# A change to a kernel

A Trainium2 kernel in raw Bass. Each change is traced through the code before it is run; then its result is given, and at the end why.

## The inputs

From the reference program:

~~~python
D_MODEL = 2048
BATCH = 1
SEQ = 512
DEPTH = 1
DEC_BATCH = 8
DEC_SEQ = 1
PAST_LEN = 4096
PAGE_SIZE = 128
N_GROUPS = 4
G_WIDTH = D_MODEL // N_GROUPS
A_CONV = 3
RET_HEADS = 4
RET_DK = G_WIDTH // RET_HEADS
RET_DV = G_WIDTH // RET_HEADS
RET_CHUNK = 128
ROPE_BASE = 10000.0
RWKV_HEAD = 64
RWKV_HEADS = G_WIDTH // RWKV_HEAD
W_LORA = 64
A_LORA = 64
G_LORA = 128
SHIFT_W = 3 * G_WIDTH + W_LORA + A_LORA + G_LORA
RWKV_GN_EPS = 64e-5
D_CONV = 31
N_MEM = 256
XA_HEADS = 4
XA_HD = D_MODEL // XA_HEADS
D_FF = 4 * D_MODEL
A_COLS = 3 * G_WIDTH
B_COLS = 4 * G_WIDTH
C_COLS = SHIFT_W
D_COLS = 2 * G_WIDTH
P_IN = A_COLS + B_COLS + C_COLS + D_COLS
EPS = 1e-6
kernel_name = 'hybrid_parallel_groups_decoder_step'
~~~

The reference program's inputs, by name, type and shape:

~~~text
x_prompt: float32 [1, 512, 2048]
x_sample: float32 [8, 1, 2048]
mem_prompt: float32 [1, 256, 2048]
state_conv_a: float32 [1, 8, 2, 512]
state_ret: float32 [1, 8, 4, 128, 128]
state_shift: float32 [1, 8, 1792]
state_wkv: float32 [1, 8, 8, 64, 64]
state_conv_d: float32 [1, 8, 30, 512]
cache_mem_k: float32 [1, 8, 256, 4, 512]
cache_mem_v: float32 [1, 8, 256, 4, 512]
g_mix: float32 [1, 2048]
w_in: float32 [1, 2048, 6400]
conv_a_w: float32 [1, 3, 512]
mu_c: float32 [1, 1792]
w0: float32 [1, 512]
w2: float32 [1, 64, 512]
a0: float32 [1, 512]
a2: float32 [1, 64, 512]
g2: float32 [1, 128, 512]
k_k: float32 [1, 512]
k_a: float32 [1, 512]
r_k: float32 [1, 512]
lnx_g: float32 [1, 512]
lnx_b: float32 [1, 512]
conv_d_w: float32 [1, 31, 512]
conv_d_b: float32 [1, 512]
ln_d_g: float32 [1, 512]
ln_d_b: float32 [1, 512]
w_out: float32 [1, 2048, 2048]
g_xa: float32 [1, 2048]
g_mem: float32 [1, 2048]
wq_x: float32 [1, 2048, 2048]
wk_x: float32 [1, 2048, 2048]
wv_x: float32 [1, 2048, 2048]
wo_x: float32 [1, 2048, 2048]
g_mlp: float32 [1, 2048]
w_up: float32 [1, 2048, 8192]
w_down: float32 [1, 8192, 2048]
g_final: float32 [2048]
~~~

## The kernel

This version passes the check below. Parts that the changes do not touch are left out, as marked.

~~~python
from contextlib import ExitStack
import numpy as np
import concourse.bass as bass
from concourse import mybir
F32 = mybir.dt.float32
F32R = mybir.dt.float32r
ACT = mybir.ActivationFunctionType
ALU = mybir.AluOpType
AX = mybir.AxisListType.X
P = 128
DM = 2048
KT = DM // P
NP = 512
NS = 8
T = NP + NS
H2 = T // 2
NM = 256
G = 512
GT = G // P
UK = 8
RING = 4
NA_T, NB_T, NC_T, ND_T = 12, 16, 14, 8
IN_T = NA_T + NB_T + NC_T + ND_T
# ... lines 24 to 29 left out
U_Q = U_OUT + 2 * KT
U_O = U_Q + 2 * KT
# ... lines 32 to 35 left out
RC = 128
# ... lines 37 to 90 left out
CST = {}
# ... lines 92 to 96 left out
W_COLS = 38400
OFF_X = 2 * KT * T
OFF_RSTD = OFF_X + KT * T
OFF_ACC = OFF_RSTD + T
OFF_SQ = OFF_ACC + T
OFF_STG = OFF_SQ + 2 * T
OFF_MISC = OFF_STG + 2 * T
OFF_Y = W_COLS - KT * T
XA_SCALE = float(512) ** -0.5
# ... lines 106 to 108 left out
        self.eng, self.sem, self.n, self.base = eng, sem, 0, 0
    def done(self, ins):
        self.n += 1
        ins.then_inc(self.sem, 1)
        self.eng.wait_ge(self.sem, self.base + self.n)
    def tell(self, ins, sem, value):
        ins.then_inc(sem, 1)
        self.eng.wait_ge(sem, value)
def program(nc, A, O):
    ctx = ExitStack()
    with ctx:
        sems = {}
        def S(name):
            if name not in sems:
                sems[name] = ctx.enter_context(nc.semaphore(name))
            return sems[name]
        def at(kind, name):
            parts = ("mem", "x", "o", "m", "f") if kind in ("sq", "acc") else ("mem", "x", "y", "o", "a", "m")
            return parts.index(name) * (KT + (kind == "acc"))
# ... lines 128 to 130 left out
        hi = sb("hi", [P, RING, UK * P], F32R)
        lo = sb("lo", [P, RING, UK * P], F32R)
        prm = sb("prm", [P, PRM_W])
        ident, ones, swap, blk, eye2 = (sb(n, [P, CST[n][1]]) for n in ("ident", "ones", "swap", "blk", "eye2"))
        m_lt, m_le, m_lv, notfirst, epst = (sb(n, [P, CST[n][1]]) for n in ("m_lt", "m_le", "m_lv", "notfirst", "eps"))
        with nc.sbuf_tensor("work", [P, W_COLS], F32) as work:
            pass
        xh = sb("xh", [P, KT, T], F32R)
        xl = sb("xl", [P, KT, T], F32R)
        sb("between", [P, OFF_Y - 2 * KT * T])
        with nc.sbuf_tensor("uh", [P, FT, T], F32R) as uh, nc.sbuf_tensor("ul", [P, FT, T], F32R) as ul:
            pass
        mh = sb("mh", [P, KT, NM], F32R)
        ml = sb("ml", [P, KT, NM], F32R)
        sb("after", [P, 2 * FT * T - 2 * KT * NM])
# ... lines 146 to 151 stand in the diff
            v = work[:, off:off + n]
            if len(dims) == 2:
                v = v.rearrange("p (a b) -> p a b", a=dims[0])
            if len(dims) == 3:
                v = v.rearrange("p (a b c) -> p a b c", a=dims[0], b=dims[1])
            if len(dims) == 4:
                v = v.rearrange("p (a b c d) -> p a b c d", a=dims[0], b=dims[1], c=dims[2])
            return v
# ... lines 160 to 162 left out
        X = wk(OFF_X, KT, T)
# ... lines 164 to 167 left out
        sq = wk(OFF_SQ, 2, T)
        stg = wk(OFF_STG, 2, T)
        Y = wk(OFF_Y, KT, T)
        def halves(ap):
            return ap.rearrange("p (h t) -> p h t", h=2)
# ... lines 173 to 176 left out
        def gphalf(par):
            return gp[:, par, :, 0:H2]
# ... lines 179 to 225 stand in the diff
        d_in = wk(0, 2 * GT, T)
        d_up = wk(4160, GT, TAPS - 1 + NP)
# ... lines 228 to 246 left out
        def d_dve(dve, lane):
# ... lines 248 to 255 left out
            for k in range(TAPS):
                for j in range(GT):
                    x, c = d_up[:, j, k:k + NP], d_c[:, j, 0:NP]
                    w = prm[:, w0 + j * TAPS + k:w0 + j * TAPS + k + 1]
                    if k == 0:
                        ins = nc.vector.tensor_scalar(c, x, w, pr("conv_d_b", j), ALU.mult, ALU.add)
                    else:
                        dve.wait_ge(lane.sem, first + (k - 1) * GT + j + 1)
                        ins = nc.vector.scalar_tensor_tensor(out=c, in0=x, scalar=w, in1=c, op0=ALU.mult, op1=ALU.add)
                    ins.then_inc(lane.sem, 1)
                    lane.n += 1
            for j in range(GT):
                w = prm[:, w0 + j * TAPS:w0 + (j + 1) * TAPS]
                for b in range(NS):
                    ins = nc.vector.tensor_tensor(d_w[:, j, b, :], d_us[:, j, b, :], w, ALU.mult)
                    ins.then_inc(lane.sem, 1)
                    lane.n += 1
            dve.wait_ge(lane.sem, lane.n)
            lane.done(nc.vector.tensor_reduce(d_c[:, :, NP:], d_w, AX, ALU.add))
            for j in range(GT):
# ... lines 276 to 282 stand in the diff
                if j < GT - 1:
                    lane.done(ins)
            lane.tell(ins, S("d_z"), 1)
# ... lines 286 to 321 left out
        b_o = wk(24272, GT, T)
# ... lines 323 to 407 left out
        def b_dve(dve, lane):
# ... lines 409 to 432 left out
            for c in range(nchunk):
                dve.wait_ge(S("b_kv"), c + 1)
                for h in range(GT):
                    if c == 0:
                        ins = nc.vector.tensor_copy(b_s[:, h, :], mp[:, 2, h * P:(h + 1) * P])
                    else:
                        ins = nc.vector.scalar_tensor_tensor(out=b_s[:, h, :], in0=b_s[:, h, :], scalar=gam[h] ** RC,
# ... lines 440 to 448 left out
            for b in range(NS):
                dve.wait_ge(S("b_vb"), b + 1)
                for h in range(GT):
                    nc.vector.scalar_tensor_tensor(out=b_st[:, b, h, :], in0=mp[:, 2 + b % 2, h * P:(h + 1) * P],
# ... lines 453 to 459 stand in the diff
            lane.done(nc.vector.tensor_tensor(b_o, b_o, b_t, ALU.mult))
            lane.tell(nc.vector.tensor_tensor(Y[:, 4:8, :], b_o, b_g, ALU.mult), S("b_done"), 1)
# ... lines 462 to 469 left out
        c_o = wk(24960, GT, T)
# ... lines 471 to 618 left out
        def c_dve(dve, lane):
# ... lines 620 to 676 left out
            for i in range(0, NP // CH):
# ... lines 678 to 729 left out
                V.tensor_copy(c_o[:, :, ts], bank(1, GT, CH)).then_inc(S("c_oc"), 1)
                dve.wait_ge(S("c_new"), i + 1)
                dve.wait_ge(S("c_Hc"), i + 1)
# ... lines 733 to 739 stand in the diff
                lane.tell(V.scalar_tensor_tensor(out=c_a[:, j, :], in0=c_r[:, j, :], scalar=pr("r_k", j), in1=c_k[:, j, :],
                                                 op0=ALU.mult, op1=ALU.mult), S("c_rk"), j + 1)
# ... lines 742 to 764 left out
        def dve_mix(dve, lane):
            d_dve(dve, lane)
            a_dve(dve, lane)
            b_dve(dve, lane)
# ... lines 769 to 929 stand in the diff
            def load(w, n, u, s):
                sp.wait_ge(hi_ready, u - (RING - 1))
                sp.wait_ge(lo_ready, u - (RING - 1))
                sp.dma_start(raw[:, s, :], w[bass.ds(n, 1)].rearrange("a p n -> (a p) n")).then_inc(raw_landed[s], 16)
# ... lines 934 to 939 left out
            for w in range(4 * KT):
                if w == 8:
                    sp.wait_ge(S("xl"), KT + at("xl", "o"))
# ... lines 943 to 954 stand in the diff
                for i in range(0, 2 * FT // RING):
                    for s in range(RING):
                        load(A["w_up"], f * (2 * FT) + i * RING + s, u + i * RING + (U_MLP + s), s)
# ... lines 958 to 967 left out
        def _(pe):
            def product(t, par, units, u, moving, cols, ready=None, base=0, then=None):
                pe.wait_ge(evac, t + 1)
                last_unit = len(units) - 1
                for q, (s, k0) in enumerate(units):
                    pe.wait_ge(lo_ready, u + (q + 1))
                    for kt in range(UK):
                        if ready is not None:
                            pe.wait_ge(ready, base + k0 + kt + 1)
# ... lines 977 to 985 stand in the diff
                        then(q)
            def x_moving(k):
# ... lines 988 to 992 left out
            two = ((0, H2), (H2, T))
# ... lines 994 to 996 left out
            def sum_squares(name, n, cols):
                pe.wait_ge(S("acc"), n + at("acc", name))
# ... lines 999 to 1004 stand in the diff
                gemm_tile("mem", n, 0, U_KV, m_moving, mem)
                if n == 1:
# ... lines 1007 to 1013 stand in the diff
            t0 = 2 * KT + IN_T
            for n in range(KT):
                gemm_tile("y", n, t0, U_OUT)
            for n in range(KT):
# ... lines 1018 to 1028 stand in the diff
                for n in range(FT):
                    s = n % 2
                    product(f * (FT + KT) + (t0 + n), s, ((2 * s, 0), (2 * s + 1, UK)), f * (2 * FT + KT) + (U_MLP + 2 * n),
# ... lines 1032 to 1039 left out
        def _(act):
# ... lines 1041 to 1075 left out
            for k in range(KT):
                if k % 4 == 0:
                    act.wait_ge(S(f"mem_loaded{k // 4}"), 16)
                nc.scalar.activation(mh[:, k, :], Mm[:, k, :], ACT.Copy, scale=pr("g_mem", k)).then_inc(S("xh"), 1)
                if k % 4 == 1:
                    split(0, 0, k // 4)
            for k in range(KT):
                if k >= 2:
# ... lines 1084 to 1089 stand in the diff
                        split(i, u0 + RING, 2 * s)
                        split(i, u0 + RING, 2 * s + 1)
                        act.wait_ge(evac, i * 2 + (t0 + s + 3))
                        act.dma_start(dst(i * 2 + s), stg[:, s, 0:n]).then_inc(S(f"{sem}{s}"), 16)
            for n in range(2 * KT):
                split(n // 2, U_KV + RING, 2 * (n % 2))
                split(n // 2, U_KV + RING, 2 * (n % 2) + 1)
                if n == KT + 6:
# ... lines 1098 to 1103 stand in the diff
                    if n % 4 == 0:
                        act.wait_ge(S(f"x_loaded{n // 4}"), 16)
                    nc.scalar.activation(xh[:, n, :], X[:, n, :], ACT.Copy, scale=pr("g_mix", n)).then_inc(S("xh"), 1)
# ... lines 1107 to 1112 stand in the diff
            squares_and_hi("y", lambda k: Y[:, k, :], T, None, do_sq=False)
            def hi_of_x(k, g):
                nc.scalar.activation(xh[:, k, :], X[:, k, :], ACT.Copy, scale=pr(g, k)).then_inc(S("xh"), 1)
# ... lines 1116 to 1128 left out
            t0 = 2 * KT + IN_T
            residual(t0, U_OUT, "o", "g_xa", U_Q)
            root(3, T, DM, two, rstd)
            def hi_of_y(h):
                act.wait_ge(S("t_out"), HT * (h + 1))
                act.wait_ge(S("s_out"), h + 1)
                for k in range(h * HT, (h + 1) * HT):
                    nc.scalar.activation(xh[:, k, :], Y[:, k, :], ACT.Copy).then_inc(S("xh"), 1)
            for u in range(2 * KT):
                split(u // RING, U_Q + RING, u % RING)
# ... lines 1139 to 1152 stand in the diff
            hid = wk(OFF_MISC, 2, T)
            usq = wk(OFF_SQ, 2, T)
            per = 2 * FT + KT
            def final_square(k):
                act.wait_ge(evac, t0 + (FB - 1) * (FT + KT) + FT + k + 3)
# ... lines 1158 to 1190 left out
        def _(dve):
# ... lines 1192 to 1212 left out
                        nc.vector.tensor_tensor(xl[:, k, 0:n], src(k), xh[:, k, 0:n].bitcast(F32), ALU.subtract).then_inc(S("xl"), 1)
                    if do_sq:
                        accumulate(name, k, n)
            def invert(k, n, r):
                dve.wait_ge(S("root"), k)
                lane.done(nc.vector.reciprocal(r[:, 0:n], r[:, 0:n]))
            def stage_tile(n, t0, u0, cols, scale):
# ... lines 1220 to 1229 stand in the diff
                nc.vector.scalar_tensor_tensor(out=ml[:, k, :], in0=Mm[:, k, :], scalar=pr("g_mem", k), in1=mh[:, k, :].bitcast(F32),
                                               op0=ALU.mult, op1=ALU.subtract).then_inc(S("xl"), 1)
# ... lines 1232 to 1235 left out
            for n in range(2 * KT):
# ... lines 1237 to 1239 left out
                if n < KT:
                    dve.wait_ge(S("xh"), n + 1 + at("xh", "x"))
# ... lines 1242 to 1247 stand in the diff
            dve_mix(dve, lane)
            lows("y", lambda k: Y[:, k, :], T, None, do_sq=False)
            dve.wait_ge(S("x_again"), 16)
            def low_of_x(name, k, g):
                dve.wait_ge(S("xh"), (k + 1) + at("xh", name))
# ... lines 1253 to 1268 left out
            t0 = 2 * KT + IN_T
            residual(U_OUT, "o", "g_xa")
            invert(3, T, rstd)
            def low_of_y(h):
                for k in range(h * HT, (h + 1) * HT):
                    dve.wait_ge(S("xh"), (k + 1) + at("xh", "a"))
                    nc.vector.tensor_tensor(xl[:, k, :], Y[:, k, :], xh[:, k, :].bitcast(F32), ALU.subtract).then_inc(S("xl"), 1)
            for n in range(KT):
                if n >= HT:
# ... lines 1278 to 1291 stand in the diff
            hid = wk(OFF_MISC, 2, T)
            usq = wk(OFF_SQ, 2, T)
            per = 2 * FT + KT
            nc.vector.memset(stg[:, 0, 0:1], 0.0).then_inc(S("ul"), 2)
# ... lines 1296 to 1387 left out
~~~

## The check

Each version is built for the chip and then run in the instruction-level simulator with its race detector on. The run must end, and the outputs must be finite and agree with the reference within bounds. A version can fail by a data race, a semaphore race, a deadlock, NaN or inf, wrong values, a read of memory that it has not written, or a refusal by the build. The simulator fills memory that was never written with NaN and refuses most reads of bytes that still belong to an earlier tile.

## Change 1, to the kernel above

~~~diff
--- before.py
+++ after.py
@@ -146,6 +146,7 @@
         gp = ctx.enter_context(nc.psum_tensor("gp", [P, 2, 2, 512], F32))
         mp = ctx.enter_context(nc.psum_tensor("mp", [P, 4, 512], F32))
         pt = nc.dram_tensor("proj_scratch", [P, IN_T, T], F32, kind="Internal").ap()
+        vt = nc.dram_tensor("v_scratch", [P, 2, DM], F32, kind="Internal").ap()
         xt = nc.dram_tensor("x_scratch", [P, KT, T], F32, kind="Internal").ap()
         def wk(off, *dims):
             n = int(np.prod(dims))
@@ -179,47 +180,51 @@
         raw_landed = [S(f"raw_landed{s}") for s in range(RING)]
         hi_ready, lo_ready, unit_done, evac = S("hi_ready"), S("lo_ready"), S("unit_done"), S("evac")
         two_halves = ((0, H2), (H2, T))
+        NORMS = {"d": 0, "b": 1, "c": 2}
+        PER_NORM = {"src": (1, 1, 1), "mean": (1, GT, GT), "var": (1, GT, GT), "std": (1, GT, GT), "xc": (GT, GT, GT), "sq": (GT, GT, GT)}
+        def base(tag, what):
+            return sum(PER_NORM[what][:NORMS[tag]])
         def norm_pe(pe, tag, lhsT, src, sqt, joint):
-            pe.wait_ge(S(tag + "_src"), 1)
-            mean, var = (0, "_mean", src), (2, "_var", sqt)
+            pe.wait_ge(S("norm_src"), base(tag, "src") + 1)
+            mean, var = (0, "norm_mean", src), (2, "norm_var", sqt)
             steps = [(j, *x) for x in (mean, var) for j in range(GT)] if joint else [(j, *x) for j in range(GT) for x in (mean, var)]
             for j, bank, sem, m in steps:
                 if bank == 0 and not joint and j:
-                    pe.wait_ge(S(tag + "_xc"), j)
+                    pe.wait_ge(S("norm_xc"), base(tag, "xc") + j)
                 if bank == 2:
-                    pe.wait_ge(S(tag + "_sq"), j + 1)
+                    pe.wait_ge(S("norm_sq"), base(tag, "sq") + j + 1)
                     if not joint and j:
-                        pe.wait_ge(S(tag + "_std"), j)
+                        pe.wait_ge(S("norm_std"), base(tag, "std") + j)
                 for h, (c0, c1) in enumerate(two_halves):
                     last = nc.tensor.matmul(mp[:, bank + h, 0:H2], lhsT[:, :], m[:, j, c0:c1],
                                             start=(j == 0 or not joint), stop=(j == GT - 1 or not joint))
                 if not joint or j == GT - 1:
-                    last.then_inc(S(tag + sem), 1)
+                    last.then_inc(S(sem), 1)
         def norm_act(act, tag, src, sqt, n, eps, joint):
             for j in range(GT):
-                act.wait_ge(S(tag + "_xc"), j + 1)
-                nc.scalar.activation(sqt[:, j, :], src[:, j, :], ACT.Square).then_inc(S(tag + "_sq"), 1)
+                act.wait_ge(S("norm_xc"), base(tag, "xc") + j + 1)
+                nc.scalar.activation(sqt[:, j, :], src[:, j, :], ACT.Square).then_inc(S("norm_sq"), 1)
                 if not joint:
-                    act.wait_ge(S(tag + "_var"), j + 1)
+                    act.wait_ge(S("norm_var"), base(tag, "var") + j + 1)
                     nc.scalar.activation(halves(sqt[:, j, :]), mp[:, 2:4, 0:H2], ACT.Sqrt, scale=1.0 / n,
-                                         bias=epst[:, eps:eps + 1]).then_inc(S(tag + "_std"), 1)
+                                         bias=epst[:, eps:eps + 1]).then_inc(S("norm_std"), 1)
             if joint:
-                act.wait_ge(S(tag + "_var"), 1)
+                act.wait_ge(S("norm_var"), base(tag, "var") + 1)
                 nc.scalar.activation(halves(sqt[:, 0, :]), mp[:, 2:4, 0:H2], ACT.Sqrt, scale=1.0 / n,
-                                     bias=epst[:, eps:eps + 1]).then_inc(S(tag + "_std"), 1)
+                                     bias=epst[:, eps:eps + 1]).then_inc(S("norm_std"), 1)
         def norm_dve(dve, lane, tag, src, sqt, n, joint):
             for j in range(GT):
-                dve.wait_ge(S(tag + "_mean"), 1 if joint else j + 1)
+                dve.wait_ge(S("norm_mean"), base(tag, "mean") + (1 if joint else j + 1))
                 nc.vector.scalar_tensor_tensor(out=halves(src[:, j, :]), in0=mp[:, 0:2, 0:H2], scalar=-1.0 / n,
-                                               in1=halves(src[:, j, :]), op0=ALU.mult, op1=ALU.add).then_inc(S(tag + "_xc"), 1)
+                                               in1=halves(src[:, j, :]), op0=ALU.mult, op1=ALU.add).then_inc(S("norm_xc"), 1)
                 if not joint:
-                    dve.wait_ge(S(tag + "_std"), j + 1)
+                    dve.wait_ge(S("norm_std"), base(tag, "std") + j + 1)
                     lane.done(nc.vector.reciprocal(sqt[:, j, :], sqt[:, j, :]))
-                    dve.wait_ge(S(tag + "_xc"), j + 1)
+                    dve.wait_ge(S("norm_xc"), base(tag, "xc") + j + 1)
                     lane.done(nc.vector.tensor_tensor(src[:, j, :], src[:, j, :], sqt[:, j, :], ALU.mult))
             if joint:
-                dve.wait_ge(S(tag + "_std"), 1)
-                dve.wait_ge(S(tag + "_xc"), GT)
+                dve.wait_ge(S("norm_std"), base(tag, "std") + 1)
+                dve.wait_ge(S("norm_xc"), base(tag, "xc") + GT)
                 lane.done(nc.vector.reciprocal(sqt[:, 0, :], sqt[:, 0, :]))
                 for j in range(GT):
                     lane.done(nc.vector.tensor_tensor(src[:, j, :], src[:, j, :], sqt[:, 0, :], ALU.mult))
@@ -276,7 +281,7 @@
                 ins = nc.vector.tensor_scalar(d_c[:, j, NP:], d_c[:, j, NP:], pr("conv_d_b", j), None, ALU.add)
                 if j < GT - 1:
                     lane.done(ins)
-            lane.tell(ins, S("d_src"), 1)
+            lane.tell(ins, S("norm_src"), 1)
             norm_dve(dve, lane, "d", d_c, d_t, G, True)
             for j in range(GT):
                 ins = nc.vector.tensor_scalar(d_c[:, j, :], d_c[:, j, :], pr("ln_d_g", j), pr("ln_d_b", j), ALU.mult, ALU.add)
@@ -453,7 +458,7 @@
                                                    scalar=b_k[:, h, NP + b:NP + b + 1], in1=b_st[:, b, h, :],
                                                    op0=ALU.mult, op1=ALU.add).then_inc(S("b_st_new"), 1)
             dve.wait_ge(S("b_os"), 1)
-            lane.tell(nc.vector.tensor_copy(b_o[:, :, NP:], mp[:, 1, 0:GT * NS].rearrange("p (a b) -> p a b", a=GT)), S("b_src"), 1)
+            lane.tell(nc.vector.tensor_copy(b_o[:, :, NP:], mp[:, 1, 0:GT * NS].rearrange("p (a b) -> p a b", a=GT)), S("norm_src"), 2)
             norm_dve(dve, lane, "b", b_o, b_t, RC, False)
             lane.tell(nc.vector.tensor_copy(b_vs[:, 0, 0:1], b_o[:, 0, 0:1]), S("b_normed"), 1)
             dve.wait_ge(S("b_sig"), 1)
@@ -733,7 +738,7 @@
                 V.tensor_tensor(c_S, bank(2, GT, P), x_H, ALU.add).then_inc(S("c_state"), 1)
             dve.wait_ge(S("c_state"), NP // CH + 1)
             dve.wait_ge(S("c_oc"), NP // CH)
-            lane.tell(V.tensor_copy(work[:, 29608:29609], c_o[:, 0, 0:1]), S("c_src"), 1)
+            lane.tell(V.tensor_copy(work[:, 29608:29609], c_o[:, 0, 0:1]), S("norm_src"), 3)
             norm_dve(dve, lane, "c", c_o, c_t, 64, False)
             for j in range(GT):
                 lane.done(V.tensor_scalar(c_o[:, j, :], c_o[:, j, :], pr("lnx_g", j), pr("lnx_b", j), ALU.mult, ALU.add))
@@ -769,161 +774,189 @@
             c_dve(dve, lane)
         HT = KT // 4
         NT = NP // P
-        k_t = wk(OFF_X, KT, NM)
-        v_n = wk(OFF_X + KT * NM, 2, KT * P)
-        v_t = wk(OFF_ACC, KT, NM)
+        PH = 2 * HT
+        NBUF = 5
+        EV_Q = 2 * KT + IN_T + KT + 2
+        k_h = tuple(wk(OFF_X + 2048 * n, HT, NM) for n in range(2))
+        v_h = tuple(wk(OFF_X + 2048 * n + 1024, 2, HT * P) for n in range(2))
         p_r = wk(OFF_ACC, NT, NM)
         p_t = wk(OFF_ACC, 2, NP)
-        s_kv = tuple(wk(OFF_ACC + 1024 * (n + 1), 1024) for n in range(3))
-        OFF_S = OFF_ACC + 4096
-        p_m = wk(OFF_S, 3, NT)
-        s_s = wk(OFF_S + 12, 2, NS)
-        s_pt = wk(OFF_S + 28, 2, NS)
-        s_m = wk(OFF_S + 44, 4)
-        s_r = wk(OFF_S + 48, NM)
-        EV_Q = 2 * KT + IN_T + KT + 2
-        PH = 2 * HT
-        FINISHED = {3 * PH: 0, 3 * PH + 1: 1, 3 * PH + 6: 2, 4 * PH + 6: 3}
-        def slices_at(step):
-            h, j = step // PH, step % PH
-            if j < 4:
-                return [("k", h, 2 * j), ("k", h, 2 * j + 1)] if h < 4 else []
-            first = (("v", h - 1, 2 * j - 4), ("v", h, 2 * j - 12))[j >= 6]
-            return [(first[0], first[1], first[2] + n) for n in range(2)] if 0 <= first[1] < 4 else []
-        order = {}
-        for step in range(5 * PH):
-            for one in slices_at(step):
-                order[one] = len(order)
-        assert len(order) == 2 * 4 * NS
-        def cache_loads(sp, step):
-            for kind, h, b in slices_at(step):
-                i = order[kind, h, b]
-                if i >= 3:
-                    sp.wait_ge(S("cache_used"), i - 2)
-                else:
-                    sp.wait_ge(S("v_nat"), 8)
-                if kind == "k":
-                    sp.dma_start(s_kv[i % 3], A["cache_k"][b][:, h * 1024:(h + 1) * 1024]).then_inc(S(f"cache_loaded{i % 3}"), 16)
-                else:
-                    sp.dma_start(s_kv[i % 3].rearrange("p (m c) -> p m c", m=2),
-                                 A["cache_v"][b].rearrange("p (m c) -> p m c", m=2)[:, :, h * 512:(h + 1) * 512]).then_inc(S(f"cache_loaded{i % 3}"), 16)
+        q_m = wk(OFF_ACC + 1024, HT, NS, 32)
+        p_s = wk(OFF_ACC + 2048, 2, NS, 32)
+        o_r = wk(OFF_ACC + 2560, HT * P)
+        s_r = wk(OFF_ACC + 3072, NM)
+        p_m = wk(OFF_ACC + 3328, 3, NT)
+        s_m = wk(OFF_ACC + 3340, 4)
+        s_kv = tuple(wk(OFF_X + 4096 + 1024 * n, 4, 256) for n in range(4)) + (wk(OFF_ACC + 3344, 4, 256),)
+        spare = wk(OFF_MISC + T, 2, 2, P)
+        def piece(kind, h, i):
+            return 16 * h + i + 8 * (kind == "v")
+        def cache_load(sp, n):
+            h, i = n // 16, n % 8
+            if n >= NBUF:
+                sp.wait_ge(S("cache_used"), n - NBUF + 1)
+            if n % 16 < 8:
+                bg, d = i // 4, i % 4
+                src = A["cache_k"][4 * bg:4 * bg + 4].rearrange("b p c -> p b c")[:, :, (h * HT + d) * NM:(h * HT + d + 1) * NM]
+            else:
+                ch, bg, m = i // 4, (i // 2) % 2, i % 2
+                c0 = m * DM + h * 512 + ch * 256
+                src = A["cache_v"][4 * bg:4 * bg + 4].rearrange("b p c -> p b c")[:, :, c0:c0 + 256]
+            sp.dma_start(s_kv[n % NBUF], src).then_inc(S(f"cache_loaded{n % NBUF}"), 16)
+        def head_load(sp, h):
+            if h >= 2:
+                sp.wait_ge(S("t_out"), HT * (h - 1))
+            sp.dma_start(k_h[h % 2], O["mem_k"][:, h * HT:(h + 1) * HT, :]).then_inc(S(f"head_loaded{h % 2}"), 16)
+            sp.dma_start(v_h[h % 2], vt[:, :, h * 512:(h + 1) * 512]).then_inc(S(f"head_loaded{h % 2}"), 16)
+        def act_exp(act, h):
+            act.wait_ge(S("t_bias"), h + 1)
+            for t in range(NT):
+                nc.scalar.activation(p_r[:, t, :], mp[:, t // 2, (t % 2) * NM:(t % 2 + 1) * NM], ACT.Exp, scale=XA_SCALE,
+                                     bias=p_m[:, 1, t:t + 1], accum_out=p_m[:, 2, t:t + 1]).then_inc(S("t_exp"), 1)
+        def act_sample_exp(act, h):
+            act.wait_ge(S("s_bias"), h + 1)
+            nc.scalar.activation(s_r, mp[:, 3, 0:NM], ACT.Exp, scale=XA_SCALE, bias=s_m[:, 1:2],
+                                 accum_out=s_m[:, 2:3]).then_inc(S("s_exp"), 1)
         def act_attn(act, step):
             h, j = step // PH, step % PH
-            if j == 0 and h < 4:
-                act.wait_ge(S("t_bias"), h + 1)
+            if j == 0:
+                act_exp(act, h)
+            if j == 3:
+                act_sample_exp(act, h)
+        def pe_scores(pe, h):
+            pe.wait_ge(evac, EV_Q + HT * (h + 1))
+            pe.wait_ge(S(f"head_loaded{h % 2}"), 32 * (h // 2 + 1))
+            if h:
+                pe.wait_ge(S("t_out"), h * HT)
+            for t in range(NT):
+                for d in range(HT):
+                    last = nc.tensor.matmul(mp[:, t // 2, (t % 2) * NM:(t % 2 + 1) * NM], Y[:, h * HT + d, t * P:(t + 1) * P],
+                                            k_h[h % 2][:, d, :], start=(d == 0), stop=(d == HT - 1))
+            last.then_inc(S("t_scores"), 1)
+        def pe_probs(pe, h):
+            pe.wait_ge(S("t_norm"), h + 1)
+            for m in range(2):
                 for t in range(NT):
-                    nc.scalar.activation(p_r[:, t, :], mp[:, t // 2, (t % 2) * NM:(t % 2 + 1) * NM], ACT.Exp, scale=XA_SCALE,
-                                         bias=p_m[:, 1, t:t + 1], accum_out=p_m[:, 2, t:t + 1]).then_inc(S("t_exp"), 1)
-            if j == 4 and h < 4:
-                act.wait_ge(S("s_bias"), h + 1)
-                nc.scalar.activation(s_r[0:NS, :], mp[0:NS, 3, 256:512], ACT.Exp, scale=XA_SCALE, bias=s_m[0:NS, 1:2],
-                                     accum_out=s_m[0:NS, 2:3]).then_inc(S("s_exp"), 1)
-        def pe_values(pe):
-            pe.wait_ge(S("kv_loaded"), 32)
-            for n in range(8):
-                if n >= 4:
-                    pe.wait_ge(S("v_nat"), n - 3)
+                    last = nc.tensor.transpose(mp[:, m, t * P:(t + 1) * P], p_r[:, t, m * P:(m + 1) * P], ident[:, :])
+            last.then_inc(S("t_tr"), 1)
+        def pe_out(pe, h):
+            pe.wait_ge(S("t_pt"), h + 1)
+            for d in range(HT):
+                if d >= 2:
+                    pe.wait_ge(S("t_out"), h * HT + d - 1)
+                for m in range(2):
+                    last = nc.tensor.matmul(mp[:, d % 2, :], v_h[h % 2][:, m, d * P:(d + 1) * P], p_t[:, m, :], start=(m == 0), stop=(m == 1))
+                last.then_inc(S("t_o"), 1)
+        def pe_keys(pe, h, i0, i1):
+            if i0 == 0:
+                pe.wait_ge(S("s_q"), h + 1)
+                if h:
+                    pe.wait_ge(S("s_p"), h)
+            for i in range(i0, i1):
+                n, bg, d = piece("k", h, i), i // 4, i % 4
+                pe.wait_ge(S(f"cache_loaded{n % NBUF}"), 16 * (n // NBUF + 1))
                 for j in range(4):
-                    k = (n % 4) * 4 + j
-                    last = nc.tensor.transpose(mp[:, n % 4, j * P:(j + 1) * P], v_t[:, k, (n // 4) * P:(n // 4 + 1) * P], ident[:, :])
-                last.then_inc(S("v_tr"), 1)
+                    last = nc.tensor.matmul(mp[32 * j:32 * j + 32, 3, 0:NM], q_m[:, d, 4 * bg + j, :], s_kv[n % NBUF][:, j, :],
+                                            start=(i == 0), stop=(i == 7))
+                last.then_inc(S("cache_used"), 1)
+        def pe_sample_probs(pe, h):
+            pe.wait_ge(S("s_norm"), h + 1)
+            for m in range(2):
+                last = nc.tensor.transpose(mp[:, 3, NM + m * P:NM + (m + 1) * P], s_r[:, m * P:(m + 1) * P], ident[:, :])
+            last.then_inc(S("s_tr"), 1)
+        def pe_values(pe, h, i0, i1):
+            if i0 == 0:
+                pe.wait_ge(S("s_p"), h + 1)
+                if h:
+                    pe.wait_ge(S("s_out"), h)
+            for i in range(i0, i1):
+                n, ch, bg, m = piece("v", h, i), i // 4, (i // 2) % 2, i % 2
+                pe.wait_ge(S(f"cache_loaded{n % NBUF}"), 16 * (n // NBUF + 1))
+                for j in range(4):
+                    last = nc.tensor.matmul(mp[32 * j:32 * j + 32, 2, ch * 256:(ch + 1) * 256], p_s[:, m, 4 * bg + j, :], s_kv[n % NBUF][:, j, :],
+                                            start=(i % 4 == 0), stop=(i % 4 == 3))
+                last.then_inc(S("cache_used"), 1)
+        def pe_rows(pe, h):
+            pe.wait_ge(S("s_rows"), h + 1)
+            for d in range(HT):
+                last = nc.tensor.transpose(mp[:, 2, d * P:(d + 1) * P], o_r[:, d * P:(d + 1) * P], ident[:, :])
+            last.then_inc(S("s_back"), 1)
         def pe_attn(pe, step):
             h, j = step // PH, step % PH
-            if j == 0 and h < 4:
-                pe.wait_ge(evac, EV_Q + 4 * (h + 1))
-                pe.wait_ge(S("v_nat"), 8)
+            if j == 0:
                 if h:
-                    pe.wait_ge(S("t_out"), h * HT)
-                for t in range(NT):
-                    for d in range(HT):
-                        last = nc.tensor.matmul(mp[:, t // 2, (t % 2) * NM:(t % 2 + 1) * NM], Y[:, h * HT + d, t * P:(t + 1) * P],
-                                                k_t[:, h * HT + d, :], start=(d == 0), stop=(d == HT - 1))
-                last.then_inc(S("t_scores"), 1)
-            if j == 2 and h < 4:
-                pe.wait_ge(S("t_norm"), h + 1)
-                for m in range(2):
-                    for t in range(NT):
-                        last = nc.tensor.transpose(mp[:, m, t * P:(t + 1) * P], p_r[:, t, m * P:(m + 1) * P], ident[:, :])
-                last.then_inc(S("t_tr"), 1)
-            if j == 3 and h < 4:
-                pe.wait_ge(S("t_pt"), h + 1)
-                for d in range(HT):
-                    if d >= 2:
-                        pe.wait_ge(S("t_out"), h * HT + d - 1)
-                    for m in range(2):
-                        k = h * HT + d
-                        last = nc.tensor.matmul(mp[:, d % 2, :], v_n[:, m, k * P:(k + 1) * P], p_t[:, m, :], start=(m == 0), stop=(m == 1))
-                    last.then_inc(S("t_o"), 1)
-            if j == 4 and h < 4:
-                pe.wait_ge(S("s_sc"), h + 1)
-                for m in range(2):
-                    last = nc.tensor.matmul(mp[0:NS, 3, 256 + m * P:256 + (m + 1) * P], s_s[:, m, :], ident[:, :], start=True, stop=True)
-                last.then_inc(S("s_tr"), 1)
-            if j == 5 and h < 4:
-                pe.wait_ge(S("s_norm"), h + 1)
-                for m in range(2):
-                    last = nc.tensor.matmul(mp[:, 3, 64 + m * NS:64 + (m + 1) * NS], s_r[0:NS, m * P:(m + 1) * P], ident[0:NS, 0:NS], start=True, stop=True)
-                last.then_inc(S("s_trb"), 1)
-            if j == 0 and 1 <= h <= 3 or j == 6 and h < 4:
-                pe.wait_ge(S("s_ptc"), h + (j == 6))
-            if j == 6 and 1 <= h < 4:
-                pe.wait_ge(S("s_out"), h)
-            for kind, hh, b in slices_at(step):
-                i = order[kind, hh, b]
-                pe.wait_ge(S(f"cache_loaded{i % 3}"), 16 * (i // 3 + 1))
-                if kind == "k":
-                    kc = s_kv[i % 3].rearrange("p (d m) -> p d m", d=HT)
-                    for m in range(2):
-                        for d in range(HT):
-                            k, col = hh * HT + d, m * NS + b
-                            last = nc.tensor.matmul(mp[:, 3, col:col + 1], kc[:, d, m * P:(m + 1) * P], Y[:, k, NP + b:NP + b + 1],
-                                                    start=(d == 0), stop=(d == HT - 1))
-                else:
-                    vc = s_kv[i % 3].rearrange("p (m c) -> p m c", m=2)
-                    for d in range(HT):
-                        for m in range(2):
-                            col = d * NS + b
-                            last = nc.tensor.matmul(mp[:, 2, col:col + 1], vc[:, m, d * P:(d + 1) * P], s_pt[:, m, b:b + 1],
-                                                    start=(m == 0), stop=(m == 1))
-                last.then_inc(S("cache_used"), 1)
-        def dve_values(dve):
-            for n in range(8):
-                dve.wait_ge(S("v_tr"), n + 1)
-                nc.vector.tensor_copy(v_n[:, n // 4, (n % 4) * 512:(n % 4 + 1) * 512], mp[:, n % 4, :]).then_inc(S("v_nat"), 1)
+                    pe_rows(pe, h - 1)
+                pe_scores(pe, h)
+            if j == 2:
+                pe_probs(pe, h)
+            if j == 3:
+                pe_out(pe, h)
+            if j < 4:
+                pe_keys(pe, h, 2 * j, 2 * j + 2)
+            if j == 4:
+                pe_sample_probs(pe, h)
+            if j >= 5:
+                pe_values(pe, h, 3 * (j - 5), min(3 * (j - 4), 8))
+        def dve_spread_q(dve, lane, h):
+            if h == 0:
+                lane.done(nc.vector.memset(q_m, 0.0))
+                lane.done(nc.vector.memset(p_s, 0.0))
+            else:
+                dve.wait_ge(S("cache_used"), piece("k", h - 1, 7) + 1)
+            lane.done(nc.vector.tensor_copy(q_m[:, :, 0:4, 0], Y[:, h * HT:(h + 1) * HT, NP:NP + 4]))
+            lane.tell(nc.vector.tensor_copy(q_m[:, :, 4:8, 1], Y[:, h * HT:(h + 1) * HT, NP + 4:NP + 8]), S("s_q"), h + 1)
+        def dve_back(dve, lane, h):
+            dve.wait_ge(S("s_back"), h + 1)
+            rows = mp[:, 2, :].rearrange("p (d j r) -> p d j r", d=HT, j=4)
+            lane.done(nc.vector.tensor_copy(Y[:, h * HT:(h + 1) * HT, NP:NP + 4], rows[:, :, :, 0]))
+            lane.tell(nc.vector.tensor_copy(Y[:, h * HT:(h + 1) * HT, NP + 4:NP + 8], rows[:, :, :, 1]), S("s_out"), h + 1)
+        def dve_norm(dve, lane, h):
+            V = nc.vector
+            dve.wait_ge(S("t_scores"), h + 1)
+            lane.done(V.tensor_reduce(p_m[:, 0, :], mp[:, 0:2, :].rearrange("p a (b m) -> p (a b) m", b=2), AX, ALU.max))
+            lane.tell(V.tensor_scalar(p_m[:, 1, :], p_m[:, 0, :], -XA_SCALE, None, ALU.mult), S("t_bias"), h + 1)
+            dve.wait_ge(S("t_exp"), (h + 1) * NT)
+            lane.done(V.reciprocal(p_m[:, 2, :], p_m[:, 2, :]))
+            lane.tell(V.tensor_tensor(p_r, p_r, p_m[:, 2, :].unsqueeze(2).broadcast_to([P, NT, NM]), ALU.mult), S("t_norm"), h + 1)
+        def dve_probs(dve, h):
+            dve.wait_ge(S("t_tr"), h + 1)
+            nc.vector.tensor_copy(p_t, mp[:, 0:2, :]).then_inc(S("t_pt"), 1)
+        def dve_out(dve, h):
+            for d in range(HT):
+                dve.wait_ge(S("t_o"), h * HT + d + 1)
+                nc.vector.tensor_copy(Y[:, h * HT + d, 0:NP], mp[:, d % 2, :]).then_inc(S("t_out"), 1)
+        def dve_sample_norm(dve, lane, h):
+            V = nc.vector
+            dve.wait_ge(S("cache_used"), piece("k", h, 7) + 1)
+            lane.done(V.tensor_reduce(s_m[:, 0:1], mp[:, 3, 0:NM], AX, ALU.max))
+            lane.tell(V.tensor_scalar(s_m[:, 1:2], s_m[:, 0:1], -XA_SCALE, None, ALU.mult), S("s_bias"), h + 1)
+            dve.wait_ge(S("s_exp"), h + 1)
+            lane.done(V.reciprocal(s_m[:, 2:3], s_m[:, 2:3]))
+            lane.tell(V.tensor_scalar(s_r, s_r, s_m[:, 2:3], None, ALU.mult), S("s_norm"), h + 1)
+        def dve_sample_probs(dve, lane, h):
+            dve.wait_ge(S("s_tr"), h + 1)
+            cols = mp[:, 3, NM:2 * NM].rearrange("p (m j r) -> p m j r", m=2, j=4)
+            lane.done(nc.vector.tensor_copy(p_s[:, :, 0:4, 0], cols[:, :, :, 0]))
+            lane.tell(nc.vector.tensor_copy(p_s[:, :, 4:8, 1], cols[:, :, :, 1]), S("s_p"), h + 1)
+        def dve_rows(dve, lane, h):
+            dve.wait_ge(S("cache_used"), piece("v", h, 7) + 1)
+            lane.tell(nc.vector.tensor_copy(o_r, mp[:, 2, :]), S("s_rows"), h + 1)
         def dve_attn(dve, lane, step):
-            V = nc.vector
             h, j = step // PH, step % PH
-            if j == 0 and h < 4:
-                dve.wait_ge(S("t_scores"), h + 1)
-                lane.done(V.tensor_reduce(p_m[:, 0, :], mp[:, 0:2, :].rearrange("p a (b m) -> p (a b) m", b=2), AX, ALU.max))
-                lane.tell(V.tensor_scalar(p_m[:, 1, :], p_m[:, 0, :], -XA_SCALE, None, ALU.mult), S("t_bias"), h + 1)
-                dve.wait_ge(S("t_exp"), (h + 1) * NT)
-                lane.done(V.reciprocal(p_m[:, 2, :], p_m[:, 2, :]))
-                lane.tell(V.tensor_tensor(p_r, p_r, p_m[:, 2, :].unsqueeze(2).broadcast_to([P, NT, NM]), ALU.mult), S("t_norm"), h + 1)
-            if j == 2 and h < 4:
-                dve.wait_ge(S("t_tr"), h + 1)
-                V.tensor_copy(p_t, mp[:, 0:2, :]).then_inc(S("t_pt"), 1)
+            if j == 0:
+                if h:
+                    dve_spread_q(dve, lane, h)
+                    dve_back(dve, lane, h - 1)
+                dve_norm(dve, lane, h)
+            if j == 2:
+                dve_probs(dve, h)
             if j == 3:
-                for d in range(HT if h < 4 else 0):
-                    dve.wait_ge(S("t_o"), h * HT + d + 1)
-                    V.tensor_copy(Y[:, h * HT + d, 0:NP], mp[:, d % 2, :]).then_inc(S("t_out"), 1)
-                if h < 4:
-                    dve.wait_ge(S("cache_used"), order["k", h, NS - 1] + 1)
-                    lane.tell(V.tensor_copy(s_s, mp[:, 3, 0:2 * NS].rearrange("p (m c) -> p m c", m=2)), S("s_sc"), h + 1)
-            if j == 4 and h < 4:
-                dve.wait_ge(S("s_tr"), h + 1)
-                lane.done(V.tensor_reduce(s_m[0:NS, 0:1], mp[0:NS, 3, 256:512], AX, ALU.max))
-                lane.tell(V.tensor_scalar(s_m[0:NS, 1:2], s_m[0:NS, 0:1], -XA_SCALE, None, ALU.mult), S("s_bias"), h + 1)
-                dve.wait_ge(S("s_exp"), h + 1)
-                lane.done(V.reciprocal(s_m[0:NS, 2:3], s_m[0:NS, 2:3]))
-                lane.tell(V.tensor_scalar(s_r[0:NS, :], s_r[0:NS, :], s_m[0:NS, 2:3], None, ALU.mult), S("s_norm"), h + 1)
-            if j == 5 and h:
-                dve.wait_ge(S("cache_used"), order["v", h - 1, NS - 1] + 1)
-                lane.tell(V.tensor_copy(Y[:, (h - 1) * HT:h * HT, NP:], mp[:, 2, 0:HT * NS].rearrange("p (k b) -> p k b", k=HT)),
-                          S("s_out"), h)
-            if j == 5 and h < 4:
-                dve.wait_ge(S("s_trb"), h + 1)
-                lane.tell(V.tensor_copy(s_pt, mp[:, 3, 64:64 + 2 * NS].rearrange("p (m c) -> p m c", m=2)), S("s_ptc"), h + 1)
+                dve_out(dve, h)
+                dve_sample_norm(dve, lane, h)
+            if j == 4:
+                dve_sample_probs(dve, lane, h)
+            if j == 7:
+                dve_rows(dve, lane, h)
         block = ctx.enter_context(nc.Block())
         @block.sync
         def _(sp):
@@ -943,12 +976,18 @@
                     sp.dma_start(xt, X).then_inc(S("x_spilled"), 16)
                 if w == 9:
                     sp.wait_ge(S("ss"), 3)
-                    sp.dma_start(v_t, O["mem_v"]).then_inc(S("kv_loaded"), 16)
+                    sp.wait_ge(S("s_q"), 1)
                     sp.wait_ge(S("x_spilled"), 16)
-                    sp.dma_start(k_t, O["mem_k"]).then_inc(S("kv_loaded"), 16)
-                for step in range(5 * PH):
-                    if w == min(step + 14, 2 * KT + 4):
-                        cache_loads(sp, step)
+                    head_load(sp, 0)
+                    head_load(sp, 1)
+                if w == 20:
+                    head_load(sp, 2)
+                if w == 28:
+                    head_load(sp, 3)
+                for n in range(16 * 4):
+                    step = n // 16 * PH + (n % 16 // 2 if n % 16 < 8 else 5 + (n % 8) // 3)
+                    if w == min(step + 13, 2 * KT + 4):
+                        cache_load(sp, n)
                 load(A["w_q" if w < 2 * KT else "w_o"], w % (2 * KT), U_Q + w, w % RING)
             for f in range(0, FB):
                 u = f * (2 * FT + KT)
@@ -977,9 +1016,9 @@
                         wh = hi[:, s, kt * P:(kt + 1) * P]
                         wl = lo[:, s, kt * P:(kt + 1) * P]
                         xhi, xlo = moving(k0 + kt)
-                        for w, m, a, b in ((wh, xhi, kt == 0 and q == 0, False), (wh, xlo, False, False),
-                                           (wl, xhi, False, kt == UK - 1 and q == last_unit)):
-                            for h, (c0, c1) in enumerate(cols):
+                        for h, (c0, c1) in enumerate(cols):
+                            for w, m, a, b in ((wh, xhi, kt == 0 and q == 0, False), (wh, xlo, False, False),
+                                               (wl, xhi, False, kt == UK - 1 and q == last_unit)):
                                 last = nc.tensor.matmul(gp[:, par, h, 0:c1 - c0], w, m[:, c0:c1], start=a, stop=b)
                     last.then_inc(unit_done, 1)
                     if then:
@@ -999,6 +1038,26 @@
                 for h, (c0, c1) in enumerate(cols):
                     last = nc.tensor.matmul(mp[:, h, 0:c1 - c0], ones[:, :], acc[:, c0:c1], start=True, stop=True)
                 return last
+            def turn_values(n):
+                pe.wait_ge(evac, KT + n + 3)
+                if n >= 2:
+                    pe.wait_ge(S("v_turned"), n - 1)
+                for m in range(2):
+                    last = nc.tensor.transpose(mp[:, 2 + n % 2, m * P:(m + 1) * P], stg[:, n % 2, m * P:(m + 1) * P], ident[:, :])
+                last.then_inc(S("v_tr"), 1)
+            def part(n, q, kt0, kt1, base=None):
+                s = 2 * n + q
+                pe.wait_ge(lo_ready, U_O + s + 1)
+                for kt in range(kt0, kt1):
+                    k = q * UK + kt
+                    if base is not None:
+                        pe.wait_ge(S("xl"), base + k + 1)
+                    for h, (c0, c1) in enumerate(two):
+                        for w, m, a, b in ((hi, xh, k == 0, False), (hi, xl, False, False), (lo, xh, False, k == KT - 1)):
+                            last = nc.tensor.matmul(gp[:, n, h, 0:H2], w[:, s, kt * P:(kt + 1) * P], m[:, k, c0:c1], start=a, stop=b)
+                if n == 0 and q == 0:
+                    last.then_inc(unit_done, 1)
+                return last
             mem = ((0, NM),)
             pe.wait_ge(S("norm_consts"), 48)
             for n in range(2 * KT):
@@ -1007,7 +1066,11 @@
                     sum_squares("mem", KT + 1, mem).then_inc(S("ss"), 1)
                 if n == KT + 4:
                     sum_squares("x", KT + 1, two).then_inc(S("ss"), 1)
-            pe.wait_ge(S("const_loaded"), 16 * 8)
+                if n == KT:
+                    pe.wait_ge(S("const_loaded"), 16 * 8)
+                if n > KT:
+                    turn_values(n - KT - 1)
+            turn_values(KT - 1)
             for n in range(IN_T):
                 gemm_tile("x", n, 2 * KT, U_IN)
             pe_mix(pe)
@@ -1018,11 +1081,22 @@
                 gemm_tile("o", n, t0 + KT, U_Q, then=(lambda q, n=n: pe_attn(pe, 2 * (n - HT) + q)) if n >= HT else None)
                 if n == 0:
                     sum_squares("o", KT + 1, two).then_inc(S("ss"), 1)
-                if n == 2:
-                    pe_values(pe)
-            for step in range(3 * PH, 5 * PH):
-                pe_attn(pe, step)
-            for n in range(KT):
+            pe_rows(pe, 2)
+            pe_scores(pe, 3)
+            pe_keys(pe, 3, 0, 8)
+            pe.wait_ge(evac, t0 + 2 * KT + 2)
+            part(0, 0, 0, UK, at("xl", "a"))
+            pe_probs(pe, 3)
+            part(0, 1, 0, UK // 2, at("xl", "a"))
+            pe_out(pe, 3)
+            pe_sample_probs(pe, 3)
+            part(1, 0, 0, UK)
+            pe_values(pe, 3, 0, 8)
+            part(1, 1, 0, UK // 2)
+            pe_rows(pe, 3)
+            part(0, 1, UK // 2, UK, at("xl", "a")).then_inc(unit_done, 2)
+            part(1, 1, UK // 2, UK).then_inc(unit_done, 1)
+            for n in range(2, KT):
                 gemm_tile("a", n, t0 + 2 * KT, U_O)
             t0 += 3 * KT
             for f in range(0, FB):
@@ -1084,6 +1158,9 @@
                     act.wait_ge(S("acc"), k + at("acc", "mem"))
                 nc.scalar.activation(sq[:, k % 2, 0:NM], Mm[:, k, :], ACT.Square).then_inc(S("sq"), 1)
             root(1, NM, DM, ((0, NM),), rstd)
+            def turned_store(n):
+                act.wait_ge(S("v_turned"), n + 1)
+                act.dma_start(vt[:, :, n * P:(n + 1) * P], spare[:, n % 2, :, :]).then_inc(S(f"v_stored{n % 2}"), 16)
             def store_loop(tiles, t0, u0, dst, n, sem):
                 for i in range(0, tiles // 2):
                     for s in range(2):
@@ -1098,6 +1175,8 @@
                     root(2, T, DM, two, rstdx)
                 act.wait_ge(evac, n + 3)
                 act.dma_start(O["mem_k" if n < KT else "mem_v"][:, n % KT, :], stg[:, n % 2, 0:NM]).then_inc(S(f"stored{n % 2}"), 16)
+                if n > KT:
+                    turned_store(n - KT - 1)
                 if n < KT:
                     if n == 0:
                         act.wait_ge(S("xl"), KT)
@@ -1107,6 +1186,7 @@
                     if n >= 2:
                         act.wait_ge(S("acc"), n + at("acc", "x"))
                     nc.scalar.activation(sq[:, n % 2, :], X[:, n, :], ACT.Square).then_inc(S("sq"), 1)
+            turned_store(KT - 1)
             store_loop(IN_T, 2 * KT, U_IN, lambda n: pt[:, bass.ds(n, 1), :].rearrange("p a t -> p (a t)"), T, "stored")
             act_mix(act, lane)
             act.dma_start(X, A["x_t"]).then_inc(S("x_again"), 16)
@@ -1139,14 +1219,16 @@
                 if u >= PH:
                     act_attn(act, u - PH)
             act.wait_ge(unit_done, U_O)
-            for step in range(3 * PH, 5 * PH):
-                act_attn(act, step)
-                if step in FINISHED:
-                    hi_of_y(FINISHED[step])
-                if step == 3 * PH + 3:
-                    act.wait_ge(S("t_out"), 4 * HT)
-                    for c in range(4):
-                        act.dma_start(X[:, 4 * c:4 * c + 4, :], xt[:, 4 * c:4 * c + 4, :]).then_inc(S(f"x_loaded{c}"), 16)
+            hi_of_y(0)
+            hi_of_y(1)
+            act_exp(act, 3)
+            hi_of_y(2)
+            act_sample_exp(act, 3)
+            act.wait_ge(S("t_out"), 4 * HT)
+            act.wait_ge(S("cache_used"), 64)
+            for c in range(4):
+                act.dma_start(X[:, 4 * c:4 * c + 4, :], xt[:, 4 * c:4 * c + 4, :]).then_inc(S(f"x_loaded{c}"), 16)
+            hi_of_y(3)
             residual(t0 + 2 * KT, U_O, "m", "g_mlp", U_MLP)
             root(4, T, DM, two, rstd)
             t0 += 3 * KT
@@ -1220,10 +1302,17 @@
                 s = n % 2
                 dve.wait_ge(unit_done, 2 * n + u0 + 2)
                 dve.wait_ge(S(f"stored{s}"), 16 * ((n + t0) // 2 + 1))
+                if KT + 2 <= n + t0 < 2 * KT + 2:
+                    dve.wait_ge(S("v_tr"), n + t0 - KT - 1)
                 if cols == NM:
                     nc.vector.tensor_tensor(stg[:, s, 0:NM], gp[:, s, 0, 0:NM], scale[:, 0:NM], ALU.mult).then_inc(evac, 1)
                 else:
                     nc.vector.tensor_tensor(halves(stg[:, s, :]), gphalf(s), halves(scale[:, :]), ALU.mult).then_inc(evac, 1)
+            def turned(n):
+                dve.wait_ge(S("v_tr"), n + 1)
+                if n >= 2:
+                    dve.wait_ge(S(f"v_stored{n % 2}"), 16 * (n // 2))
+                nc.vector.tensor_copy(spare[:, n % 2, :, :], mp[:, 2 + n % 2, 0:NM].rearrange("p (m c) -> p m c", m=2)).then_inc(S("v_turned"), 1)
             nc.vector.memset(acc[:, 0:NM], 0.0).then_inc(S("acc"), 1)
             for k in range(KT):
                 dve.wait_ge(S("xh"), k + 1)
@@ -1242,6 +1331,9 @@
                     nc.vector.scalar_tensor_tensor(out=xl[:, n, :], in0=X[:, n, :], scalar=pr("g_mix", n), in1=xh[:, n, :].bitcast(F32),
                                                    op0=ALU.mult, op1=ALU.subtract).then_inc(S("xl"), 1)
                     accumulate("x", n, T)
+                if n > KT:
+                    turned(n - KT - 1)
+            turned(KT - 1)
             dve.wait_ge(S("const_loaded"), 16 * 8)
             for n in range(IN_T):
                 stage_tile(n, 2 * KT, U_IN, T, rstdx)
@@ -1278,14 +1370,23 @@
                     dve_attn(dve, lane, 2 * (n - HT))
                 dve.wait_ge(unit_done, 2 * n + (U_Q + 2))
                 nc.vector.tensor_tensor(halves(Y[:, n, :]), gphalf(n % 2), halves(rstd[:, :]), ALU.mult).then_inc(evac, 1)
-                if n == 2:
-                    dve_values(dve)
                 if n >= HT:
                     dve_attn(dve, lane, 2 * (n - HT) + 1)
-            for step in range(3 * PH, 5 * PH):
-                dve_attn(dve, lane, step)
-                if step in FINISHED:
-                    low_of_y(FINISHED[step])
+                if n == HT - 1:
+                    dve_spread_q(dve, lane, 0)
+            dve_spread_q(dve, lane, 3)
+            dve_back(dve, lane, 2)
+            low_of_y(0)
+            low_of_y(1)
+            dve_norm(dve, lane, 3)
+            low_of_y(2)
+            dve_probs(dve, 3)
+            dve_out(dve, 3)
+            dve_sample_norm(dve, lane, 3)
+            dve_sample_probs(dve, lane, 3)
+            dve_rows(dve, lane, 3)
+            dve_back(dve, lane, 3)
+            low_of_y(3)
             residual(U_O, "m", "g_mlp", True)
             invert(4, T, rstd)
             t0 += 3 * KT
~~~

### Trace

**Step 1, inventory.**
- Hunk 1 adds DRAM `vt`.
- Hunk 2 merges the per-tag norm semaphores into `norm_*` with `base(tag, what)`. Hunks 3 to 5 emit `norm_src` 1, 2, 3.
- Hunk 6 lays attention out anew in `work` (`k_h`, `v_h`, `q_m`, `p_s`, `o_r`, five `s_kv`, `spare`) and uses `mp` banks 0 to 3 with 32-row column tiles.
- Hunk 7: SP issues `head_load` and `cache_load`. Hunk 8 puts the `cols` loop outside the loop over the three products in `product`.
- Hunks 9 to 11: PE gains `turn_values` and `part`, and a new tail.
- Hunks 12 to 14: ACT gains `turned_store`, semaphores `v_stored0/1`, and a tail. Hunks 15 to 17: DVE gains the `v_tr` wait, `turned`, `dve_spread_q`, and a tail.

**Step 2, norm counts.** The mix order on DVE is d, a, b, c. `mean` is (1,4,4), so the bases are 0, 1, 5. For `xc` they are 0, 4, 8, and for `std` 0, 1, 5. Joint d raises mean and std once; b and c raise them four times. The last c wait is mean 9, xc 12, std 9, equal to the totals. The order inside `pe_mix` and `act_mix` is left out. The printed counts close.

**Step 3, layout.** T = 520, OFF_X = 16640, OFF_ACC = 25480, OFF_STG = 27040, OFF_MISC = 28080, OFF_Y = 30080. The heads fill 16640 to 20736 and `s_kv[0..3]` 20736 to 24832, below OFF_RSTD = 24960. `q_m` is 26504 to 27528, `p_s` to 28040, `o_r` to 28552, `s_r` to 28808, `p_m` and `s_m` to 28824, `s_kv[4]` 28824 to 29848. All lie below `Y`. `spare` is 28600 to 29112, so it shares words with `s_r`, `p_m`, `s_m` and `s_kv[4]`. That needs the `spare` stores to have ended by then.

**Step 4, key and value products.** In `pe_keys`, piece i = 0 starts all four quadrants of bank 3, and i = 4 (bg = 1) accumulates row 1 onto the same quadrants. `memset(q_m, 0.0)` zeroes every other column, so rows 2 to 31 score 0 and exp stays finite. In `pe_values`, `start=(i % 4 == 0)` at i = 4 clears bits of bank 2 when the ch = 0 group is already closed. The Trainium skill's PSUM page says that bits, not data, are cleared, so columns 0 to 255 survive. `cols[:, :, :, 0]` and `[..., 1]` read back batch j and batch 4 + j. Correct.

**Step 5, banks under attention.** Bank 3: DVE reads the maximum after `cache_used`, ACT exponentiates after `s_bias`, PE transposes after `s_norm`, and the next keys wait `s_p`. Bank 2: `cache_used`, `s_rows`, `s_back`, `s_out` alternate in turn. Banks 0 and 1: `pe_scores` waits `t_out` at h*HT. These close.

**Step 6, can SP block for ever?** `w == 9` waits `s_q` 1, raised after tile 3, which needs units 0 to 7, already loaded. Piece 0 goes out at w = 13 and is used after unit 8. Piece 5 goes out at w = 15 and waits `cache_used` 1, from step 0. Piece 13 waits 9, from step 5. `head_load(2)` at w = 20 waits `t_out` 4, from step 3, after unit 11. At w = 36 pieces 46 to 63 wait up to `cache_used` 59. PE reaches that with units U_O to U_O+3, whose loads at w = 32 to 35 are already issued. No cycle.

**Step 7, the tail.** PE runs scores(3), keys, `part(0,0)` needing xl 8 (`low_of_y(0)`, `(1)`), probs, and `part(0,1)` to k = 11 needing `low_of_y(2)`. ACT provides `hi_of_y(2)` once `s_out` is 3 from `dve_back(2)`. Then out, sample probs, values, rows, and `dve_back(3)` gives `s_out` 4 for `hi_of_y(3)`. `unit_done` rises 1 + 2 + 1 = 4, the four units. `gp` start flags fall at k = 0 once per bank. The wait `evac >= t0+2*KT+2` frees both parities. `X` is reloaded after `t_out` 16 and `cache_used` 64. Closed.

**Step 8, turning V.** `turn_values(0)` waits `evac` 19, so tile 16 is in `stg`. The restaging of tile 18 waits `v_tr` 1, and tile 33 waits 16. Banks 2 and 3 are reused after `v_turned` n-1. The stg and bank side is sound.

**Step 9, does anything wait for the last turned stores?** The store is `act.dma_start(vt[:, :, n * P:(n + 1) * P], spare[:, n % 2, :, :]).then_inc(S(f"v_stored{n % 2}"), 16)`. Its only waiter is `dve.wait_ge(S(f"v_stored{n % 2}"), 16 * (n // 2))` in `turned`.
- n = 2 waits `v_stored0` 16, so store 0 has landed.
- n = 8 waits 64, stores 0, 2, 4, 6.
- n = 14 and 15 wait 112, which covers stores up to 12 and 13.

The totals reach 128 on each semaphore, and no added line waits for 128. The names are new in this diff, so the unchanged omitted lines cannot be expected to name them.

**Step 10, the reader of those bytes.** `head_load(sp, 3)` reads `vt[:, :, 1536:2048]`, columns written by stores 12 to 15. It waits only `t_out` 8, with `ss`, `s_q` and `x_spilled` earlier on SP. `t_out` orders DVE and PE work, not completion of the DMAs for n = 14 and 15. Heads 0 to 2 read stores 0 to 11 and are covered through DVE's waits. So half of head 3's read has no completion semaphore behind it. Likewise `s_kv[4]`, first filled by piece 4, writes 28824 to 29112, inside `spare[:, 1]` (28856 on) and the end of `spare[:, 0]`, still formally read by those two stores.

**Step 11, could a later DMA supply the order?** ACT later stores `pt` tiles, and `stored` is waited. The Trainium skill's DMA page says that a semaphore increment lands after earlier writes of the same SDMA engine, so a later 16-engine DMA would in practice trail these stores. The page also says completion is not FIFO per issuing engine, and that a dependent DMA needs the first DMA's completion semaphore. Here that semaphore is never consulted, so the order rests on engine sharing and elapsed time, not on a wait for the store.

**Step 12, DVE reading its own Y.** At n = 3 the evacuation `tensor_tensor(halves(Y[:, n, :]), ...)` raises `evac`. Then `dve_spread_q(0)` copies `Y[:, 0:4, NP:NP + 4]`. Between them stand two memsets, each with `lane.done`. DVE waits the lane semaphore, never `evac`. The VectorE page says one intervening op removes the stale read, so values are right, but the producer's own count is unobserved. In contrast, c's tail waits `c_oc` even after the later `c_state`. This is a second, weaker exposure, repeated for heads 1 to 3.

**Step 13, forecast.** Counts, banks, arithmetic and progress close. The strongest fault is the unwaited pair of `v_scratch` stores against `head_load(3)` and the reuse of `spare`. The Y read of step 12 is met earlier but may be accepted. Both are ordering faults with likely correct values, so the race detector is expected to speak first. A pass remains possible if it credits queue order.

Verdict before the run: it fails with a data race (chance of passing: 36 in 100).

### Result

The version passed the check. It also gave the right result on a Trainium2 chip.

## Why change 1 passed

A near version deadlocked:

~~~text
DeadlockException: Deadlock detected!
simulate(): machine quiescent with 62 timeline(s) still parked — deadlock:
  core 0 I-14746: parked on SemWait { wait: SyncWait { sync_type: semaphore, id: 108, ant_name: Some("xl"), wait_mode: sem_ge_imm, wait_value: Some(65), wait_reg: None }, receive_overhead_ns: 29 }
  core 0 I-14765: par
~~~

From that version to this one:

~~~diff
--- before.py
+++ after.py
@@ -987,5 +987,5 @@
                 for n in range(16 * 4):
                     step = n // 16 * PH + (n % 16 // 2 if n % 16 < 8 else 5 + (n % 8) // 3)
-                    if w == min(step + 13, 2 * KT + 3):
+                    if w == min(step + 13, 2 * KT + 4):
                         cache_load(sp, n)
                 load(A["w_q" if w < 2 * KT else "w_o"], w % (2 * KT), U_Q + w, w % RING)
~~~

The tightest place is where SP queues the last cache pieces. `cache_load` n waits `cache_used` n - 4. With `min(step + 13, 2 * KT + 4)`, pieces 46 to 63 are issued at w = 36, after the unit of w = 35.

ACT needs that unit early. `split(u // RING, U_Q + RING, u % RING)` runs four units ahead, so its u = 31 trip takes the unit of w = 35. Only after that loop come `hi_of_y(0)` and `act_exp(act, 3)`.

With `+ 3`, pieces 43 to 63 precede that load. `pe_keys(pe, 3, 0, 8)` can bring `cache_used` to 56, which admits piece 60; piece 61 needs 57. PE then stands in `part(0, 0, ...)` waiting `xl` at 64 + 1 = 65, the value in the message. DVE's `low_of_y(0)` needs ACT's `xh`, ACT needs the unit, and SP holds the unit behind piece 61. The message names only the `xl` wait; the other links are traced from the code, with the body of `split` not printed.

With `+ 4`, ACT leaves its loop, PE runs the three parts it needs (w = 32 to 34) and starts the values, and the count moves on. The rule comes from the code: a blocking wait on an in-order queue must not precede a load that its own release needs.

The trace in hindsight. Steps 10 and 11 went wrong. They held that nothing orders the `v_stored` DMAs for n = 14 and 15 before `head_load(sp, 3)`. DVE's `stage_tile` waits `16 * ((n + t0) // 2 + 1)` on `stored0` and `stored1`, so by n = 2 and 3 of the `IN_T` loop it needs `pt` stores issued after `turned_store(KT - 1)`. Both kinds have 128 partitions outermost, so 16 engines. The DMA page says each engine's increment lands after all its earlier writes, across queues; the full count therefore covers the turned stores. SP inherits this through `s_q` 1. Step 11 quoted that rule and then dismissed it.

Step 12 also misjudged heads 1 to 3: `dve_rows`, whose `lane.tell` waits for its own `s_rows` count, follows the last `Y` evacuation before `dve_spread_q`. For head 0 the two memsets intervene, each with `lane.done`, and DVE's wait on a later instruction of its own covers the evacuation before it.

Step 6 found no cycle, correctly, but followed only SP and PE; ACT's four-unit lookahead, the real margin, went unvisited. It also asked for one unit too many on PE: `pe_values(pe, 3, 0, 8)` comes before `part(1, 1, ...)`, so `cache_used` 59 needs only U_O to U_O+2. Step 13 built its forecast on steps 10 to 12 and fell with them. Step 1 also numbered seventeen hunks where there are eighteen.

To carry over. When blocking cache loads share an in-order queue with weight loads, follow every consumer of the next weight unit, including an engine that converts units ahead, before placing the waits. Before calling a DMA unwaited, check whether a later DMA from the same issuing engine (here ACT), over the same 16 engines, is waited to its full count.
